# A change to a kernel

A Trainium2 kernel in raw Bass. Each change is traced through the code before it is run; then its result is given, and at the end why.

## The inputs

From the reference program:

~~~python
D_MODEL = 1024
BATCH = 1
SEQ = 256
DEPTH = 1
NORM_EPS = 1e-6
RWKV_HEAD = 64
RWKV_HEADS = D_MODEL // RWKV_HEAD
RWKV_DIM = RWKV_HEADS * RWKV_HEAD
DECAY_LORA = 64
ICLR_LORA = 64
GATE_LORA = 160
GN_EPS = 64e-5
RWKV_SPLIT = (RWKV_DIM, RWKV_DIM, RWKV_DIM, DECAY_LORA, ICLR_LORA, GATE_LORA)
RWKV_COLS = sum(RWKV_SPLIT)
NSA_HEAD = 64
NSA_HEADS = D_MODEL // NSA_HEAD
NSA_GROUPS = 4
NSA_HPG = NSA_HEADS // NSA_GROUPS
NSA_KV = NSA_GROUPS * NSA_HEAD
CMP_BLOCK = 32
CMP_STRIDE = 16
CMP_HIDDEN = 128
SLC_BLOCK = 64
N_SELECT = 16
WINDOW = 512
Q_BLOCK = 128
NSA_SPLIT = (NSA_HEADS * NSA_HEAD,) + (NSA_KV,) * 6 + (3 * NSA_HEADS,)
NSA_COLS = sum(NSA_SPLIT)
GATE_COLS = 2 * D_MODEL
IN_COLS = RWKV_COLS + NSA_COLS + GATE_COLS
D_FF = ((8 * D_MODEL // 3 + 255) // 256) * 256
CONV_W = 3
NEG_INF = -1e30
TINY = 1e-30
FORCE = 1e9
DEPTH_2 = 2
BLOCK = 128
EPS = 1e-6
HEAD_DIM = 64
SB_HEADS = 8
SW_HEADS = 8
SW_KV_HEADS = 2
SW_GROUP = SW_HEADS // SW_KV_HEADS
def setup_inputs(seed=0):
    out = dict(first_inputs(seed))
    for name, value in second_inputs(seed + 1).items():
        if name != "x":
            out[name + "_2"] = value
    return out
def setup_inputs(seed=0):
    import zlib
    import numpy as np
    out = dict(_drawn_inputs(seed))
    spreads = {}
    factors = {'rwkv_ln_b': 3.568,
     'cmp_pos_k': 8.0,
     'ffn_conv_b': 3.046,
     'attn_norm_2': 6.861,
     'ffn_norm_2': 4.414,
     'even_sinks_2': 8.0,
     'mla_q_norm_2': 8.0,
     'mla_kv_norm_2': 8.0,
     'final_norm_2': 2.842}
    for name, (base, spread) in spreads.items():
        noise = np.random.default_rng([zlib.crc32(name.encode()), seed]).standard_normal(out[name].shape)
        drawn = base * np.exp(spread * noise) if base else spread * noise
        out[name] = __import__('jax').numpy.asarray(drawn.astype(out[name].dtype))
    for name, factor in factors.items():
        out[name] = (out[name] * factor).astype(out[name].dtype)
    return out
~~~

## The kernel

This version passes the check below. Parts that the changes do not touch are left out, as marked.

~~~python
from contextlib import ExitStack
import math
import numpy as np
import concourse.bass as bass
from concourse import mybir
F32 = mybir.dt.float32
F32R = mybir.dt.float32r
I32 = mybir.dt.int32
ALU = mybir.AluOpType
ACT = mybir.ActivationFunctionType
AX = mybir.AxisListType.X
P = 128
S = 256
D = 1024
KT = D // P
NB = S // P
HD = 64
H = D // HD
PAIRS = H // 2
CH = 64
NC = S // CH
GROUPS = 4
HPG = H // GROUPS
N_CMP = (S - 32) // 16 + 1
SB_HEADS = 8
SW_HEADS = 8
Q_RANK, KV_RANK, ROPE = 384, 256, 32
F_FF = 2816
FT = F_FF // P
RING = 4
UNIT = 2048
# ... lines 32 to 34 left out
C_DECAY = math.exp(-0.5)
SCALE = HD ** -0.5
MLA_SCALE = (HD + ROPE) ** -0.5
KEYS = P + S
PLAN = [("lora", 1), ("rwkv", 16), ("nsa_q", 4), ("nsa_k", 4), ("nsa_v", 2), ("cmp", 2),
# ... lines 40 to 46 stand in the diff
for _name, _n in PLAN:
    U[_name] = N_UNITS
    N_UNITS += _n
CONST = [("ident", 128), ("headsum", 128), ("ones", 128), ("chunk", 256), ("tri", 128),
# ... lines 51 to 62 left out
N_SMALL = 0
# ... lines 64 to 71 left out
def build(nc, ins, out):
    weights, aux_d, const_d, small_d, rows_d, swbias_d, x_d, pos_d = ins
    with ExitStack() as ctx:
        def sb(name, shape, dt=F32):
            return ctx.enter_context(nc.sbuf_tensor(name, shape, dt))
        def sem(name):
            return ctx.enter_context(nc.semaphore(name))
        ps = [ctx.enter_context(nc.psum_tensor(f"ps{i}", [P, 512], F32)) for i in range(8)]
# ... lines 80 to 84 left out
        stat = sb("stat", [P, 20])
# ... lines 86 to 93 left out
            ring = region.enter_context(nc.sbuf_tensor("ring", [P, RING, UNIT], F32))
# ... lines 95 to 97 left out
            arena = region.enter_context(nc.sbuf_tensor("arena", [P, ARENA], F32))
        with ExitStack() as region:
# ... lines 100 to 104 left out
            region.enter_context(nc.sbuf_tensor("below_late", [P, LATE - 4 * UNIT], F32))
            late_r = region.enter_context(nc.sbuf_tensor("late_r", [P, 3, UNIT], F32R))
        sb("below_arena", [P, RING * UNIT + 3 * KT * S])
        w_hi, w_lo = sb("w_hi", [P, 2, UNIT], F32R), sb("w_lo", [P, 2, UNIT], F32R)
        h_hi, h_lo = sb("h_hi", [P, KT, S], F32R), sb("h_lo", [P, KT, S], F32R)
        a_hi, a_lo = sb("a_hi", [P, FT, S], F32R), sb("a_lo", [P, FT, S], F32R)
        top = [0]
        def carve(*shape):
            n = int(np.prod(shape))
            a = arena[:, top[0]:top[0] + n]
            top[0] += n
            assert top[0] <= ARENA, top[0]
            if len(shape) == 1:
                return a
            names = "abcd"[:len(shape)]
            pat = f"p ({' '.join(names)}) -> p {' '.join(names)}"
            return a.rearrange(pat, **{k: v for k, v in zip(names, shape)})
        def const(name):
            return cst[:, CO[name][0]:CO[name][1]]
        def small(name):
            return sml[:, SO[name][0]:SO[name][1]]
        ident = const("ident")
        headsum = const("headsum")
        ones = const("ones")
# ... lines 129 to 161 left out
        BK = carve(NC, 2, CH)
        AR = carve(NC, 2, CH)
        LR = [carve(2, NC, 2 * CH).rearrange("p h c (w t) -> p h c w t", w=2) for _ in range(2)]
        GR = [carve(NC, 2, CH) for _ in range(2)]
        SUV = [carve(NC, 2, CH) for _ in range(2)]
        BKT = [carve(NC, 2, CH) for _ in range(2)]
# ... lines 168 to 171 left out
        PQ = [carve(2, NC, CH) for _ in range(2)]
# ... lines 173 to 176 left out
        top[0] = first_top
# ... lines 178 to 194 left out
        top[0] = 4 * UNIT + 2 * (KT + FT) * S
# ... lines 196 to 198 left out
        top[0] = 4 * UNIT + 2 * KT * S
        qa, ka, qb = carve(8, S), carve(8, S), carve(8, S)
        kb = carve(2, S)
        va = carve(NB, 512)
        vb = carve(NB, P)
        swb = carve(8, S)
        beta = [carve(KEYS) for _ in range(2)]
# ... lines 206 to 218 stand in the diff
        x_in, ident_in, cst_in, first_sq, hT_ready, first_xn = map(sem, (
            "x_in", "ident_in", "cst_in", "first_sq", "hT_ready", "first_xn"))
        row_in = sem("row_in")
        phase = sem("phase")
        out_done = sem("out_done")
        phases = {}
        def phase_end(e):
            phases[id(e)] = phases.get(id(e), 0) + 1
            e.drain().then_inc(phase, 1)
            e.wait_ge(phase, 4 * phases[id(e)])
        def arrived(e, u, i=0, step=RING):
            assert step == RING
            e.wait_ge(slot_full[u % RING], 16 * (u // RING + 1) + 16 * i)
        norms = ["mix", "ffn0", "attn1", "ffn1", "attn2", "ffn2"]
        sq_ready = sem("sq_ready")
        root_ready = sem("root_ready")
        xn_ready = sem("xn_ready")
        tr_ready = sem("tr_ready")
        rows_mm, x_ready, row_sq, row_rstd, post_sq, post_rstd, xn_dve, xn_act, xT_mm, hi_out, lo_out = map(sem, (
# ... lines 238 to 240 left out
        lora_mm, lora_free, gates_tanh, lora_mix, lora_tanh, lora_ready, aux_in, eps_ready = map(sem, (
            "lora_mm", "lora_free", "gates_tanh", "lora_mix", "lora_tanh", "lora_ready", "aux_in", "eps_ready"))
        zrk_ready, zs_ready, mixed, kk2_ready, cum_ready, exp_ready, rk_ready, nrm_ready, bkar_ready = map(sem, (
# ... lines 244 to 263 left out
        b_staged, s_mm, max_ready, p_ready, t_mm, pt_ready, o_mm = map(sem, (
            "b_staged", "s_mm", "max_ready", "p_ready", "t_mm", "pt_ready", "o_mm"))
        gb_done, gb_ready, m_ready = map(sem, (
            "gb_done", "gb_ready", "m_ready"))
        ff_copied, ff_conv, ff_silu, ff_act = map(sem, (
            "ff_copied", "ff_conv", "ff_silu", "ff_act"))
        g_hi_ready, g_lo_ready, oa_ready, m_hi_ready, m_lo_ready = map(sem, (
            "g_hi_ready", "g_lo_ready", "oa_ready", "m_hi_ready", "m_lo_ready"))
        one_hi_p, one_hi_d, one_lo_d, one_lo_e = map(sem, (
            "one_hi_p", "one_hi_d", "one_lo_d", "one_lo_e"))
        w_hi_d, w_hi_p, w_lo_d, w_lo_p, h_hi_ready, act_split = map(sem, (
            "w_hi_d", "w_hi_p", "w_lo_d", "w_lo_p", "h_hi_ready", "act_split"))
        FU = FT + FT // 2
# ... lines 277 to 286 left out
            return ONE + 2 <= m < ONE + 10
        def pool_units(m):
            return sum(map(by_pool, range(m + 1)))
        def one_pair(m, k):
# ... lines 291 to 297 stand in the diff
        odd_first = (U["even_f"], U["mla_down"])
        def half_of(u0, m):
            return (m + (u0 in odd_first)) % 2
        def in_steps(e, step, tail=None):
# ... lines 302 to 306 left out
                        tail(j - 1, i)
            step(FT - 1, 0)
            if tail:
                tail(FT - 2, 0)
# ... lines 311 to 319 stand in the diff
        NSA0 = HEAD0
        a_scores, a_sig, a_max, a_exp, a_rec, a_w, a_p, a_t, a_pt, a_o, att_hi, att_lo = map(sem, (
            "a_scores", "a_sig", "a_max", "a_exp", "a_rec", "a_w", "a_p", "a_t", "a_pt", "a_o", "att_hi", "att_lo"))
        probs = [sc[:, 0, :], sc[:, 1, :], b_st[:, 0, :]]
        block = ctx.enter_context(nc.Block())
        @block.sync
        def _(sp):
# ... lines 327 to 329 left out
            for u in range(RING):
                sp.dma_start(ring[:, u, :], weights[u]).then_inc(slot_full[u], 16)
# ... lines 332 to 334 left out
            with sp.Fori(1, groups) as i:
                for j in range(RING):
                    sp.wait_ge(unit_done, i * RING + (j - RING + 1))
                    sp.dma_start(ring[:, j, :], weights[i * RING + j]).then_inc(slot_full[j], 16)
            for u in range(groups * RING, N_UNITS):
                sp.wait_ge(unit_done, u - RING + 1)
                sp.dma_start(ring[:, u % RING, :], weights[u]).then_inc(slot_full[u % RING], 16)
# ... lines 342 to 346 left out
        def _(pe):
# ... lines 348 to 437 left out
            def split_product(dst, pairs, first=True, last=True, before=None):
                for n, (l, r) in enumerate(pairs):
                    for a, b in ((0, 0), (0, 1), (1, 0)):
                        if before is not None and a == b:
                            before(n)
                        m = pe.matmul(dst, l[a], r[b], start=first and n == 0 and a == b,
                                      stop=last and n == len(pairs) - 1 and a == 1)
                return m
# ... lines 446 to 471 left out
            def unit_split(name, m):
                pe.wait_ge(w_lo_d, SPLIT[name] + m + 1)
                pe.wait_ge(w_lo_p, SPLIT[name] + m + 1)
            def split_f_unit(bank, name, m, before=None):
                unit_split(name, m)
                w = [t[:].rearrange("p s (k c) -> p s k c", k=KT) for t in (w_hi, w_lo)]
                for tile in range(2):
                    ins = split_product(bank[:, tile * S:(tile + 1) * S],
# ... lines 480 to 482 left out
                ins.then_inc(unit_done, 1)
            def out_rows(name, p0):
                w = [t[:].rearrange("p s (k c) -> p s k c", k=2) for t in (w_hi, w_lo)]
                for kt in range(KT):
                    for b in range(NB):
                        for hf in range(2):
                            if b == 0 and hf == 0:
                                pe.wait_ge(att_lo, p0 + kt + 1)
                                unit_split(name, kt // 2)
                            m = split_product(ps[4 + 2 * b + hf][:],
                                              [([t[:, kt, b * P:(b + 1) * P] for t in (h_hi, h_lo)],
                                                [t[:, kt // 2 % 2, kt % 2, hf * 512:(hf + 1) * 512] for t in w])],
                                              first=kt == 0, last=kt == KT - 1)
                            if kt == KT - 1:
                                m.then_inc(rows_mm, 1)
                            if kt % 2 and b and hf and kt < KT - 1:
# ... lines 499 to 511 stand in the diff
                        p_ready_of(s - 2)
                        if s >= 3:
                            pe.wait_ge(a_pt, t - 2)
                        for kt in range(3):
                            m = pe.transpose(ps[2][:, kt * P:(kt + 1) * P], probs[(s - 2) % 3][:, kt * P:(kt + 1) * P],
                                             ident)
                        m.then_inc(a_t, 1)
                    if s >= 6:
                        next(fill, None)
                    if s >= 3:
                        h = s - 3
                        pe.wait_ge(a_pt, t0 + h + 1)
                        if h % 2 == 0 and t0 + h >= 2:
                            pe.wait_ge(att_lo, (t0 + h) // 2)
                        o = ps[3][h % 2 * HD:(h % 2 + 1) * HD, 0:S]
                        pe.matmul(o, values(h, 0), pT[:, h % 2, 0:S], start=True, stop=False)
                        m = pe.matmul(o[:, P:S], values(h, 1), pT[:, h % 2, S:KEYS], start=False, stop=True)
                        if h % 2:
                            m.then_inc(a_o, 1)
                for _ in fill:
                    pass
# ... lines 533 to 934 left out
            def even_p(s):
                if s < SB_HEADS:
                    pe.wait_ge(a_w, s + 1)
                else:
                    pe.wait_ge(a_p, s - SB_HEADS + 1)
            def even_values(s, kt):
                if s < SB_HEADS:
                    return va[:, kt, s * HD:(s + 1) * HD]
                return vb[:, kt, (s - SB_HEADS) // 4 * HD:((s - SB_HEADS) // 4 + 1) * HD]
            heads_pipeline(0, even_scores, even_bank_free, even_p, even_values, out_rows("even_out", 0))
            normed(2)
            ffn_up(U["up1"], 1)
            ffn_down(1)
# ... lines 948 to 1006 stand in the diff
        @block.scalar
        def _(act):
            def high_half(m, first):
# ... lines 1010 to 1020 left out
            def take_mixer(n):
                act.wait_ge(unit_done, U["gate_b"] + n + 1)
                dst, f = (gbT, ACT.Tanh) if n < 4 else (mT, ACT.Copy)
                act.activation(dst[:, 2 * (n % 4):2 * (n % 4) + 2, :].rearrange("p a t -> p (a t)"), ps[6 + n % 2][:], f,
                               scale=0.5 if n < 4 else 1.0).then_inc(gb_done, 1)
# ... lines 1026 to 1035 left out
            def square_post(n_post):
                for q in range(4):
                    act.wait_ge(rows_mm, 4 * n_post + q + 1)
                    act.activation(xn[:, q // 2, (q % 2) * 512:(q % 2 + 1) * 512], ps[4 + q][:], ACT.Square,
                                   scale=1.0 / 32, accum_out=stat[:, 8 + q:9 + q]).then_inc(post_sq, 1)
            def square_x(r):
                for q in range(4):
                    act.wait_ge(x_ready, 4 * r + q + 1)
                    act.activation(xn[:, q // 2, (q % 2) * 512:(q % 2 + 1) * 512],
                                   x[:, q // 2, (q % 2) * 512:(q % 2 + 1) * 512], ACT.Square,
                                   scale=1.0 / 32, accum_out=stat[:, 12 + q:13 + q]).then_inc(row_sq, 1)
            def boundary(r, u_next, gain, n_post=None):
# ... lines 1048 to 1053 left out
                act.activation(xn[:, 1, 512:D], x[:, 1, 512:D], ACT.Copy,
                               scale=stat[:, 5:6]).then_inc(xn_act, 1)
# ... lines 1056 to 1068 left out
            def split_unit(u0, m, i=0):
                arrived(act, u0 + m, i)
                act.activation(w_hi[:, half_of(u0, m), WH:], ring[:, (u0 + m) % RING, WH:],
                               ACT.Copy).then_inc(w_hi_p, 1)
                act.activation(w_hi[:, half_of(u0, m), 0:WH], ring[:, (u0 + m) % RING, 0:WH],
                               ACT.Copy).then_inc(w_hi_d, 1)
# ... lines 1075 to 1083 left out
            def softmax_scale(t, j):
                act.wait_ge(a_rec, t + 1)
                act.activation(probs[j][:, 0:P], probs[j][:, 0:P], ACT.Copy, scale=am[:, j, 10:11])
                act.activation(probs[j][:, P:KEYS], probs[j][:, P:KEYS], ACT.Copy,
                               scale=am[:, j, 11:12]).then_inc(a_p, 1)
# ... lines 1089 to 1097 stand in the diff
                    split_unit(u0, m)
            def ffn_units(u0, body, tail=None):
                def step(j, i):
                    act.wait_ge(unit_done, u0 + 4 * i + j + 1)
                    split_unit(u0, j + 2, i)
# ... lines 1103 to 1107 left out
            def ffn_conv(u0):
# ... lines 1109 to 1111 left out
                def body(j, i):
                    act.wait_ge(ff_act, 4 + 4 * i + j - 1)
                    for a in range(2):
                        p = conv_p[:, 4 * i + j, 4 * a:4 * a + 4]
                        ins = act.activation(uc[j % 2][:, a, :], ps[j % 4][:, a * S:(a + 1) * S], ACT.Identity,
                                             scale=p[:, 2:3], bias=p[:, 3:4])
                    ins.then_inc(ff_copied, 1)
                ffn_units(u0, body, tail=silu)
            def ffn_silu(u0, n_ffn):
                def body(j, i):
                    act.wait_ge(ff_act, 4 + n_ffn * FT + 4 * i + j - 1)
# ... lines 1123 to 1133 left out
            for q in range(4):
                act.wait_ge(hT_ready, q + 1)
                for k in (2 * q, 2 * q + 1):
                    m = act.activation(g_hi[:, k, :], ps[4 + q][:, (k % 2) * S:(k % 2 + 1) * S], ACT.Copy,
                                       scale=small("g_mix")[:, k:k + 1])
# ... lines 1139 to 1314 left out
            for m in range(7):
                act.wait_ge(unit_done, U["even_f"] + m + 1)
                split_unit(U["even_f"], m + 2)
                src = ps[m % 2][0:HD, :].rearrange("p (a t) -> p a t", a=2)
                dst = (qa, qa, ka, ka, qb, qb, kb)[m]
                if m < 6:
                    act.activation(dst[0:HD, 4 * (m % 2):4 * (m % 2) + 4:2, :], src, ACT.Copy,
                                   scale=1.0 if m in (2, 3) else SCALE).then_inc(e_lo, 1)
                else:
                    act.activation(kb[0:HD, 0, :], src[:, 0, :], ACT.Copy).then_inc(e_lo, 1)
# ... lines 1325 to 1328 left out
            for s in range(H + 3):
                out_weights(U["even_out"], s)
                if s < SB_HEADS:
# ... lines 1332 to 1335 left out
                    act.activation(rest[s % 2], ps[s % 2][:, 0:KEYS], ACT.Sigmoid, scale=-1.0).then_inc(a_sig, 1)
# ... lines 1337 to 1342 left out
                    act.wait_ge(a_t, s - 1)
                    act.activation(pT[:, s % 2, :], ps[2][:, 0:KEYS], ACT.Copy).then_inc(a_pt, 1)
                if s >= 3 and s % 2 == 0:
                    out_high((s - 4) // 2)
# ... lines 1347 to 1384 stand in the diff
                    out_high(KT + (s - 4) // 2)
            boundary(4, U["up2"], small("g_ffn2")[:, KT:2 * KT])
            ffn_silu(U["up2"], 2)
            square_x(5)
        @block.vector
        def _(dve):
            def attention(N, n0, finish, sink=None, middle=None):
                for s in range(N + 2):
                    if s < N:
# ... lines 1394 to 1397 left out
                        else:
                            dve.wait_ge(b_staged, n0 + s // 2 + 1)
                            dve.sem_inc(apart, 1)
                            for a, b in ((0, P), (P, KEYS)):
                                dve.tensor_tensor_reduce(out=sc[:, j, a:b], in0=ps[j][:, a:b],
                                                         in1=b_st[:, s // 2 % 2, a:b],
                                                         scale=1.0, scalar=-3e38, op0=ALU.add, op1=ALU.max,
# ... lines 1405 to 1410 left out
                    if 1 <= s <= N:
# ... lines 1412 to 1414 left out
                        if middle is None:
                            dve.drain()
                            sums = mx[:, t % 2, 4:6]
                            if sink is not None:
                                dve.tensor_tensor(mx2[:, t % 2, 0:2], sums, mx[:, t % 2, 6:8], ALU.add)
                                dve.drain()
                                sums = mx2[:, t % 2, 0:2]
# ... lines 1422 to 1478 left out
            def first_half(u0, name, m, i=0):
                dve.wait_ge(w_hi_p, SPLIT[name] + 4 * i + m + 1)
                dve.tensor_tensor(w_lo[:, half_of(u0, m), WH:], ring[:, (u0 + m) % RING, WH:],
                                  w_hi[:, half_of(u0, m), WH:].bitcast(F32), ALU.subtract).then_inc(w_lo_p, 1)
            def second_half(u0, name, m, i=0):
                dve.wait_ge(w_hi_d, SPLIT[name] + 4 * i + m + 1)
                dve.tensor_tensor(w_lo[:, half_of(u0, m), 0:WH], ring[:, (u0 + m) % RING, 0:WH],
                                  w_hi[:, half_of(u0, m), 0:WH].bitcast(F32), ALU.subtract).then_inc(w_lo_d, 1)
            def split_unit(u0, name, m, i=0):
                first_half(u0, name, m, i)
                second_half(u0, name, m, i)
# ... lines 1490 to 1633 left out
            def masks(m):
# ... lines 1635 to 1642 left out
                for hh in range(2):
                    G = ps[4 + hh][:].rearrange("p (c w t) -> p c w t", c=NC, w=2)
# ... lines 1645 to 1918 left out
            rope = const("rope")
# ... lines 1920 to 1926 left out
            dve.tensor_copy(pos_n, rope_t)
            dve.drain()
            dve.tensor_copy(rope_t, pos_n)
            dve.drain()
# ... lines 1931 to 1980 stand in the diff
                    out_low(KT + (s - 4) // 2)
            add_rows(4)
            boundary(4, U["up2"], "ffn2", small("g_ffn2")[:, KT:2 * KT])
            ffn_act(U["up2"], 2)
            add_rows(5)
            dve.wait_ge(row_in, 48)
            for b in range(NB):
                dve.wait_ge(row_rstd, 10 + b + 1)
                for hf in range(2):
                    cols = slice(hf * 512, (hf + 1) * 512)
# ... lines 1991 to 1993 left out
        def _(pool):
            def ffn_units(n_ffn):
                def split_act(j, i):
                    m = 4 * i + j
                    pool.wait_ge(ff_act, 4 + n_ffn * FT + m + 1)
                    pool.sem_inc(apart, 1)
                    pool.tensor_copy(a_hi[:, m, :], act_f[:, j % 2, :])
                    pool.drain()
                    pool.tensor_tensor(a_lo[:, m, :], act_f[:, j % 2, :], a_hi[:, m, :].bitcast(F32),
                                       ALU.subtract).then_inc(act_split, 1)
# ... lines 2004 to 2121 left out
            pool.dma_start(grow[:], rows_d[0:1, :].broadcast_to((P, D))).then_inc(row_in, 16)
# ... lines 2123 to 2128 left out
            pool.dma_start(grow[:], rows_d[1:2, :].broadcast_to((P, D))).then_inc(row_in, 16)
# ... lines 2130 to 2132 left out
            pool.dma_start(grow[:], rows_d[2:3, :].broadcast_to((P, D))).then_inc(row_in, 16)
            pool.dma_start(pos_i[:], pos_d.broadcast_to((P, S))).then_inc(rope_pos, 16)
            pool.dma_start(swb, swbias_d).then_inc(swb_in, 16)
            phase_end(pool)
            for m in range(4):
                split_whole(U["even_out"], "even_out", m)
            root_x(2)
# ... lines 2140 to 2148 stand in the diff
            ffn_units(2)
            root_x(5)
def _tiles(w, c0, c1):
    return w[:, c0:c1].reshape(w.shape[0] // P, P, c1 - c0).transpose(1, 0, 2)
def _constants():
# ... lines 2154 to 2180 left out
    rope = np.zeros((P, 3), np.float32)
    rope[HD:, 0] = np.tile(freq, 4)
# ... lines 2183 to 2192 left out
def _layout(v):
    cols = lambda a: a.reshape(-1, P).T
    w_in = v["w_in"][0]
    q0 = 3360
    kc, vc, ks, vs, kw, vw, gl, ga, gb = 4384, 4640, 4896, 5152, 5408, 5664, 5920, 5968, 6992
    units = []
    def fm(w, *ranges):
        units.append(np.concatenate([_tiles(w, a, b) for a, b in ranges], 2).reshape(P, UNIT))
# ... lines 2201 to 2238 left out
    half = ROPE // 2
    swap = np.concatenate([w[:, :r0], np.zeros((D, HD), np.float32), w[:, r0:],
                           w[:, r0 + half:], w[:, r0:r0 + half]], 1)
    for n in range(3):
# ... lines 2243 to 2254 stand in the diff
    assert weights.shape == (N_UNITS, P, UNIT), weights.shape
    aux = np.zeros((P, PAIRS, AUX), np.float32)
    heads = lambda a: a.reshape(-1, PAIRS, P)
    aux[0:64, :, 0:128] = heads(v["rwkv_w2"][0])
# ... lines 2259 to 2266 left out
    small = np.zeros((P, N_SMALL), np.float32)
# ... lines 2268 to 2285 left out
    table = v["rel_bias_table_2"][_bucket(rel)]
# ... lines 2287 to 2307 left out
~~~

## The check

Each version is built for the chip and then run in the instruction-level simulator with its race detector on. The run must end, and the outputs must be finite and agree with the reference within bounds. A version can fail by a data race, a semaphore race, a deadlock, NaN or inf, wrong values, a read of memory that it has not written, or a refusal by the build. The simulator fills memory that was never written with NaN and refuses most reads of bytes that still belong to an earlier tile.

## Change 1, to the kernel above

~~~diff
--- before.py
+++ after.py
@@ -40,7 +40,7 @@
         ("gate_b", 4), ("branch_a", 4), ("branch_b", 4), ("w_out", 4), ("up0", FT), ("down0", FT // 2),
         ("even_f", 6), ("even_kv", 1), ("even_v", 2), ("even_out", 4),
         ("up1", FT), ("down1", FT // 2),
-        ("mla_down", 3), ("mla_uq", 4), ("mla_uk", 1), ("mla_uv", 1), ("mla_out", 4),
+        ("mla_down", 3), ("mla_uq", 3), ("mla_uk", 1), ("mla_uv", 1), ("mla_uq3", 1), ("mla_out", 4),
         ("up2", FT), ("down2", FT // 2)]
 U = {}
 N_UNITS = 0
@@ -206,13 +206,18 @@
         rest = [carve(KEYS) for _ in range(2)]
         left = [carve(KEYS + 2) for _ in range(2)]
         top[0] = 4 * UNIT + 2 * KT * S
-        qm, kmT = carve(H, S), carve(H, S)
+        top[0] += 5 * S
+        qm, q_table = carve(H, S), carve(S)
+        assert top[0] == 4 * UNIT + 2 * KT * S + FT * S, top[0]
+        top[0] += 5 * S
+        kmT = carve(H, S)
         vm = carve(NB, D)
-        cq, ckv, kr = carve(3, S), carve(2, S), carve(S)
+        rt = vm[:, 0, 0:512].rearrange("p (a t) -> p a t", a=2)
+        ckv, kr = carve(2, S), carve(S)
         csq = carve(5, S)
-        rstd_f = carve(2, S)
-        posf, ang, rope_t, rope_q, rt = carve(S), carve(S), carve(S), carve(S), carve(2, S)
-        pos_n = carve(S).bitcast(I32)
+        m_stat = carve(8)
+        posf, ang, rope_t = carve(S), carve(S), carve(S)
+        pos_n, rope_q = posf.bitcast(I32), ang
         slot_full = [sem(f"slot_full{i}") for i in range(RING)]
         unit_done = sem("unit_done")
         params_in = sem("params_in")
@@ -291,7 +296,7 @@
             return [t.rearrange("p (k c) -> p k c", k=k) for t in (one_hi(m), one_lo(m))]
         SPLIT = {}
         n_split = 0
-        for name, n in (("ffn0", FU), ("even", 9), ("even_out", 4), ("ffn1", FU), ("mla", 3), ("mla_out", 4),
+        for name, n in (("ffn0", FU), ("even", 9), ("even_out", 4), ("ffn1", FU), ("mla", 9), ("mla_out", 4),
                         ("ffn2", FU)):
             SPLIT[name] = n_split
             n_split += n
@@ -311,9 +316,11 @@
                 tail(FT - 1, 0)
         WH = UNIT // 2
         e_lo, e_hi = map(sem, ("e_lo", "e_hi"))
-        m_ev, m_sq, m_sum, m_root, m_norm, rope_ready, q_lo, q_hi, kr_ready, k_lo, k_hi, rope_in = map(sem, (
-            "m_ev", "m_sq", "m_sum", "m_root", "m_norm", "rope_ready", "q_lo", "q_hi", "kr_ready", "k_lo", "k_hi",
-            "rope_in"))
+        m_mm, m_sums, m_root, m_norm, rope_ready, rope_in, rank_hi, rank_lo, qv_out, kv_out, kr_ready, kr_all = map(sem, (
+            "m_mm", "m_sums", "m_root", "m_norm", "rope_ready", "rope_in", "rank_hi", "rank_lo", "qv_out", "kv_out",
+            "kr_ready", "kr_all"))
+        MLA_MM = {name: n + 1 for n, name in enumerate((
+            "q0", "sums", "q2", "spread", "q4", "k0", "k1", "k2", "v00", "v01", "v10", "q6"))}
         apart = sem("apart")
         swb_in, rope_pos, final_ready = map(sem, ("swb_in", "rope_pos", "final_ready"))
         HEAD0 = 2
@@ -499,13 +506,15 @@
                                 m.then_inc(unit_done, 1)
                             yield
                 pe.drain().then_inc(unit_done, 1)
-            def heads_pipeline(t0, scores, bank_free, p_ready_of, values, fill):
+            def heads_pipeline(t0, scores, bank_free, p_ready_of, values, fill, early=iter(())):
                 for s in range(H + 3):
                     t = t0 + s
                     if s < H:
                         if s >= 2:
                             bank_free(s - 2)
                         scores(s, ps[s % 2]).then_inc(a_scores, 1)
+                    for _ in range(2):
+                        next(early, None)
                     if s >= 6:
                         next(fill, None)
                     if 2 <= s < H + 2:
@@ -948,59 +957,79 @@
             normed(3)
             for m in range(3):
                 split_f_unit(ps[m], "mla", m, input_ready(3) if m == 0 else None)
-            pe.wait_ge(m_sq, 1)
-            for k in range(3):
-                pe.matmul(ps[4][:, 0:S], ones, csq[:, k, :], start=k == 0, stop=k == 2)
-            for k in range(2):
-                m = pe.matmul(ps[4][:, S:2 * S], ones, csq[:, 3 + k, :], start=k == 0, stop=k == 1)
-            m.then_inc(m_sum, 1)
-            pe.wait_ge(m_norm, 1)
-            for h in range(H):
-                if h >= 2:
-                    pe.wait_ge(q_lo, h - 1)
-                    pe.wait_ge(q_hi, h - 1)
-                u = U["mla_uq"] + h // 4
-                arrived(pe, u)
-                w = ring[:, u % RING, 0:1536].rearrange("p (k c) -> p k c", k=3)
-                for k in range(3):
-                    m = pe.matmul(ps[6 + h % 2][:, 0:S], w[:, k, (h % 4) * P:(h % 4 + 1) * P], cq[:, k, :],
-                                  start=k == 0, stop=k == 2)
-                if h % 4 == 3:
-                    m.then_inc(unit_done, 1)
-                    pe.drain().then_inc(m_ev, 1)
-                else:
-                    m.then_inc(m_ev, 1)
-            u = U["mla_uk"]
-            arrived(pe, u)
-            w = ring[:, u % RING, :].rearrange("p (k c) -> p k c", k=2)
-            for t in range(8):
-                if t >= 2:
-                    pe.wait_ge(k_lo, t - 1)
-                    pe.wait_ge(k_hi, t - 1)
-                for k in range(2):
-                    m = pe.matmul(ps[t % 2][:, 0:S], w[:, k, t * P:(t + 1) * P], ckv[:, k, :], start=k == 0, stop=k == 1)
-                if t == 7:
-                    m.then_inc(unit_done, 1)
-                    pe.drain().then_inc(m_ev, 1)
-                else:
-                    m.then_inc(m_ev, 1)
-            u = U["mla_uv"]
-            arrived(pe, u)
-            w = ring[:, u % RING, :].rearrange("p (k c) -> p k c", k=2)
-            for b in range(NB):
-                for hf in range(2):
-                    for k in range(2):
-                        m = pe.matmul(ps[2 + 2 * b + hf][:], ckv[:, k, b * P:(b + 1) * P],
-                                      w[:, k, hf * 512:(hf + 1) * 512], start=k == 0, stop=k == 1)
-            m.then_inc(unit_done, 1)
-            phase_end(pe)
+            def mla_weights(m, keys, cols):
+                unit_split("mla", m)
+                return [t[:, (m + 1) % 2, 0:keys * cols].rearrange("p (k c) -> p k c", k=keys) for t in (w_hi, w_lo)]
+            def uq_pair(p, bank):
+                w = mla_weights(3 + p // 2 if p < 6 else 8, 3, 512)
+                for h in (2 * p, 2 * p + 1):
+                    mm = split_product(bank[:, (h % 2) * S:(h % 2 + 1) * S],
+                                       [([t[:, k, (h % 4) * P:(h % 4 + 1) * P] for t in w],
+                                         [t[:, k, :] for t in (a_hi, a_lo)]) for k in range(3)])
+                    if h % 2:
+                        mm.then_inc(unit_done if p % 2 else m_mm, 1)
+                    yield
+            def uv_half(hf, b, bank, signal):
+                w = mla_weights(7, 2, 1024)
+                split_product(bank[:], [([t[:, 3 + k, b * P:(b + 1) * P] for t in (a_hi, a_lo)],
+                                         [t[:, k, hf * 512:(hf + 1) * 512] for t in w])
+                                        for k in range(2)]).then_inc(signal, 1)
+            pe.wait_ge(rank_lo, 3)
+            for p, bank in enumerate((6, 7, 3, 0, 1, 2)):
+                if p == 2:
+                    pe.wait_ge(m_sums, 1)
+                    for grp, keys in ((0, range(3)), (1, range(3, 5))):
+                        for b in range(NB):
+                            for k in keys:
+                                mm = pe.matmul(ps[4][:, 4 * grp + 2 * b:4 * grp + 2 * b + 2],
+                                               csq[:, k, b * P:(b + 1) * P], ones[:, 0:2],
+                                               start=k == keys[0], stop=k == keys[-1])
+                    mm.then_inc(m_mm, 1)
+                if p == 4:
+                    pe.wait_ge(m_root, 1)
+                    for c in range(4):
+                        mm = pe.matmul(ps[5][:, c * P:(c + 1) * P], m_stat[:, 2 * c:2 * c + 1].broadcast_to((P, P)),
+                                       ident, start=True, stop=True)
+                    mm.then_inc(m_mm, 1)
+                if p == 5:
+                    pe.wait_ge(kr_ready, 1)
+                for _ in uq_pair(p, ps[bank]):
+                    pass
+            pe.wait_ge(rank_lo, 4)
+            w = mla_weights(6, 2, 1024)
+            for i in range(4):
+                if i >= 2:
+                    pe.wait_ge(qv_out, i - 1)
+                for t in (2 * i, 2 * i + 1):
+                    mm = split_product(ps[4 + i][:, (t % 2) * S:(t % 2 + 1) * S],
+                                       [([a[:, k, t * P:(t + 1) * P] for a in w],
+                                         [a[:, 3 + k, :] for a in (a_hi, a_lo)]) for k in range(2)])
+                mm.then_inc(m_mm if i < 3 else unit_done, 1)
+            pe.wait_ge(qv_out, 6)
+            uv_half(0, 0, ps[3], m_mm)
+            uv_half(0, 1, ps[2], m_mm)
+            def late_units():
+                pe.wait_ge(kv_out, 4)
+                uv_half(1, 0, ps[4], m_mm)
+                yield
+                uv_half(1, 1, ps[5], unit_done)
+                yield
+                yield from uq_pair(6, ps[6])
+                yield from uq_pair(7, ps[7])
             def mla_scores(h, bank):
-                q, k = qm[0:HD + ROPE, h, :], kmT[0:HD + ROPE, h, :]
+                pe.wait_ge(qv_out, 6 if h < 12 else h // 2 + 3)
+                pe.wait_ge(kv_out, 4)
+                pe.wait_ge(kr_all, 16)
+                q, k = qm[:, h, :], kmT[:, h, :]
                 pe.matmul(bank[:, 0:P], q[:, 0:P], k[:, 0:P], start=True, stop=True)
                 return pe.matmul(bank[:, P:KEYS], q[:, P:S], k, start=True, stop=True)
+            def mla_values(h, kt):
+                pe.wait_ge(kv_out, 5 + h // 8)
+                pe.wait_ge(qv_out, 7 + h // 8)
+                return vm[:, kt, h * HD:(h + 1) * HD]
             heads_pipeline(H, mla_scores, lambda h: pe.wait_ge(a_max, SW_HEADS + h + 1),
-                           lambda h: pe.wait_ge(a_p, SW_HEADS + h + 1),
-                           lambda h, kt: vm[:, kt, h * HD:(h + 1) * HD], out_rows("mla_out", KT))
+                           lambda h: pe.wait_ge(a_p, SW_HEADS + h + 1), mla_values, out_rows("mla_out", KT),
+                           late_units())
             normed(4)
             ffn_up(U["up2"], 2)
             ffn_down(2)
@@ -1089,9 +1118,11 @@
             def out_high(p):
                 act.wait_ge(a_o, p + 1)
                 act.activation(h_hi[:, p % KT, :], ps[3][:, 0:S], ACT.Copy).then_inc(att_hi, 1)
-            def out_weights(u0, s):
-                if s in (0, 1):
-                    split_unit(u0, s)
+            def out_weights(u0, s, s0=0):
+                if s in (s0, s0 + 1):
+                    if s == s0:
+                        act.wait_ge(unit_done, u0)
+                    split_unit(u0, s - s0)
                 if s in (9, 13):
                     m = (s - 1) // 4
                     act.wait_ge(unit_done, u0 + m - 1)
@@ -1347,38 +1378,61 @@
             boundary(2, U["up1"], small("g_ffn2")[:, 0:KT])
             ffn_silu(U["up1"], 1)
             boundary(3, U["mla_down"], small("g_attn2")[:, KT:2 * KT])
-            for m in range(3):
-                act.wait_ge(unit_done, U["mla_down"] + m + 1)
-                if m == 0:
-                    split_unit(U["mla_down"], 2)
-                for t in range(2):
-                    k = 2 * m + t
-                    if k == 5:
-                        continue
-                    dst = cq[:, k, :] if k < 3 else ckv[:, k - 3, :]
-                    act.activation(dst, ps[m][:, t * S:(t + 1) * S], ACT.Copy)
-                    e_ = act.activation(csq[:, k, :], ps[m][:, t * S:(t + 1) * S], ACT.Square)
-            e_.then_inc(m_sq, 1)
-            act.wait_ge(m_sum, 1)
-            act.activation(rstd_f[:, 0, :], ps[4][:, 0:S], ACT.Sqrt, bias=stat[:, 7:8], scale=1.0 / Q_RANK)
-            act.activation(rstd_f[:, 1, :], ps[4][:, S:2 * S], ACT.Sqrt, bias=stat[:, 7:8],
-                           scale=1.0 / KV_RANK).then_inc(m_root, 1)
+            def square_rank(k, m, t):
+                act.activation(csq[:, k, :], ps[m][:, t * S:(t + 1) * S], ACT.Square,
+                               scale=(Q_RANK if k < 3 else KV_RANK) ** -0.5)
+            down = U["mla_down"]
+            act.wait_ge(unit_done, down + 1)
+            split_unit(down, 2)
+            for k in range(2):
+                square_rank(k, 0, k)
+                ins = act.activation(a_hi[:, k, :], ps[0][:, k * S:(k + 1) * S], ACT.Copy,
+                                     scale=small("g_q")[:, k:k + 1])
+            ins.then_inc(rank_hi, 1)
             act.wait_ge(rope_in, 1)
             act.activation(rope_t, ang, ACT.Sin).then_inc(rope_ready, 1)
-            for h in range(H):
-                act.wait_ge(m_ev, h + 1)
-                act.activation(qm[0:HD, h, :], ps[6 + h % 2][0:HD, 0:S], ACT.Copy, scale=MLA_SCALE).then_inc(q_lo, 1)
-            for t in range(8):
-                act.wait_ge(m_ev, H + t + 1)
-                act.activation(kmT[0:HD, 2 * t, :], ps[t % 2][0:HD, 0:S], ACT.Copy).then_inc(k_lo, 1)
-            act.wait_ge(unit_done, U["mla_uv"] + 1)
-            for hf in range(2):
-                act.activation(vm[:, 0, hf * 512:(hf + 1) * 512], ps[2 + hf][:], ACT.Copy)
-            phase_end(act)
+            act.wait_ge(unit_done, down + 2)
+            square_rank(2, 1, 0)
+            act.activation(ckv[:, 0, :], ps[1][:, S:2 * S], ACT.Copy, scale=small("g_kv")[:, 0:1])
+            square_rank(3, 1, 1)
+            act.activation(a_hi[:, 2, :], ps[1][:, 0:S], ACT.Copy, scale=small("g_q")[:, 2:3]).then_inc(rank_hi, 1)
+            split_unit(down, 3)
+            act.wait_ge(unit_done, down + 3)
+            split_unit(down, 4)
+            act.activation(ckv[:, 1, :], ps[2][:, 0:S], ACT.Copy, scale=small("g_kv")[:, 1:2])
+            square_rank(4, 2, 0)
+            act.drain().then_inc(m_sums, 1)
+            act.wait_ge(m_mm, MLA_MM["sums"])
+            act.activation(m_stat, ps[4][:, 0:8], ACT.Copy).then_inc(m_sums, 1)
+            act.wait_ge(unit_done, down + 4)
+            split_unit(down, 5)
+            act.wait_ge(unit_done, down + 5)
+            split_unit(down, 6)
+            act.wait_ge(m_norm, 1)
+            act.activation(a_hi[:, 3:5, :].rearrange("p k t -> p (k t)"), ckv.rearrange("p k t -> p (k t)"),
+                           ACT.Copy).then_inc(rank_hi, 1)
+            act.wait_ge(unit_done, down + 6)
+            split_unit(down, 7)
+            for i in range(4):
+                if i < 3:
+                    act.wait_ge(m_mm, MLA_MM[f"k{i}"])
+                else:
+                    act.wait_ge(unit_done, U["mla_uk"] + 1)
+                for odd in range(2):
+                    ins = act.activation(kmT[0:HD, 4 * i + odd:4 * i + 4:2, :],
+                                         ps[4 + i][odd * HD:(odd + 1) * HD, :].rearrange("p (a t) -> p a t", a=2),
+                                         ACT.Copy)
+                ins.then_inc(kv_out, 1)
+            split_unit(down, 8)
+            act.wait_ge(m_mm, MLA_MM["v00"])
+            act.activation(vm[:, 0, 0:512], ps[3][:], ACT.Copy).then_inc(kv_out, 1)
             for s in range(H + 3):
-                out_weights(U["mla_out"], s)
+                out_weights(U["mla_out"], s, 3)
                 if s < H:
                     softmax_exp(SW_HEADS + s, s % 3)
+                if s == 1:
+                    act.wait_ge(m_mm, MLA_MM["v10"])
+                    act.activation(vm[:, 0, 512:D], ps[4][:], ACT.Copy).then_inc(kv_out, 1)
                 if 0 < s <= H:
                     softmax_scale(SW_HEADS + s - 1, (s - 1) % 3)
                 if s >= 3 and s % 2 == 0:
@@ -1931,50 +1985,78 @@
             for part in TWO_PI:
                 dve.scalar_tensor_tensor(ang, rope_t, -part, ang, ALU.mult, ALU.add)
                 dve.drain()
-            dve.tensor_scalar(rope_q[:, 0:1], rope[:, 1:2], 2 * math.pi, None, ALU.mult)
+            dve.tensor_scalar(m_stat[:, 0:1], rope[:, 1:2], 2 * math.pi, None, ALU.mult)
             dve.drain()
-            dve.tensor_scalar(ang, ang, rope_q[:, 0:1], None, ALU.add)
+            dve.tensor_scalar(ang, ang, m_stat[:, 0:1], None, ALU.add)
             dve.drain()
             dve.tensor_scalar(ang, ang, 3.1415925, -3.1415925, ALU.min, ALU.max).then_inc(rope_in, 1)
-            split_unit(U["mla_down"], "mla", 2)
-            dve.wait_ge(m_root, 1)
-            dve.reciprocal(rstd_f, rstd_f)
-            dve.drain()
-            for k in range(3):
-                dve.scalar_tensor_tensor(cq[:, k, :], cq[:, k, :], small("g_q")[:, k:k + 1], rstd_f[:, 0, :],
-                                         ALU.mult, ALU.mult)
+            def low_rank_part(k, m, t):
+                dve.wait_ge(rank_hi, k // 2 + 1)
+                dve.scalar_tensor_tensor(a_lo[:, k, :], ps[m][:, t * S:(t + 1) * S], small("g_q")[:, k:k + 1],
+                                         a_hi[:, k, :].bitcast(F32), ALU.mult, ALU.subtract).then_inc(rank_lo, 1)
+            def take_queries(p, bank):
+                if p % 2:
+                    dve.wait_ge(unit_done, (U["mla_uq"] + p // 2 if p < 6 else U["mla_uq3"]) + 1)
+                else:
+                    dve.wait_ge(m_mm, MLA_MM[f"q{p}"])
+                dve.tensor_tensor(qm[:, 2 * p:2 * p + 2, :], ps[bank][:].rearrange("p (a t) -> p a t", a=2),
+                                  q_table.unsqueeze(1).broadcast_to((P, 2, S)), ALU.mult).then_inc(qv_out, 1)
+            down = U["mla_down"]
+            split_unit(down, "mla", 2)
             for k in range(2):
-                m = dve.scalar_tensor_tensor(ckv[:, k, :], ckv[:, k, :], small("g_kv")[:, k:k + 1], rstd_f[:, 1, :],
-                                             ALU.mult, ALU.mult)
-            m.then_inc(m_norm, 1)
+                low_rank_part(k, 0, k)
             dve.wait_ge(rope_ready, 1)
             dve.tensor_scalar(rope_t, rope_t, rope[:, 2:3], None, ALU.mult)
             dve.drain()
             dve.tensor_scalar(rope_q, rope_t, MLA_SCALE, None, ALU.mult)
             dve.drain()
-            def rotate(dst, src, table):
-                dve.tensor_tensor(rt[HD:HD + ROPE, 0, :], src[HD:HD + ROPE], table[HD:HD + ROPE], ALU.mult)
-                dve.tensor_tensor(rt[HD:HD + ROPE, 1, :], src[HD + ROPE:P], table[HD + ROPE:P], ALU.mult)
-                dve.drain()
-                return dve.tensor_tensor(dst, rt[HD:HD + ROPE, 0, :], rt[HD:HD + ROPE, 1, :], ALU.add)
-            rotate(kr[HD:HD + ROPE], ps[2][:, S:2 * S], rope_t).then_inc(kr_ready, 1)
-            for h in range(H):
-                dve.drain()
-                dve.wait_ge(m_ev, h + 1)
-                rotate(qm[HD:HD + ROPE, h, :], ps[6 + h % 2][:, 0:S], rope_q).then_inc(q_hi, 1)
-            for t in range(8):
-                dve.wait_ge(m_ev, H + t + 1)
-                dve.tensor_copy(kmT[0:HD, 2 * t + 1, :], ps[t % 2][HD:P, 0:S]).then_inc(k_hi, 1)
-            dve.wait_ge(unit_done, U["mla_uv"] + 1)
-            for hf in range(2):
-                dve.tensor_copy(vm[:, 1, hf * 512:(hf + 1) * 512], ps[4 + hf][:])
-            phase_end(dve)
+            dve.memset(rope_q[0:HD], MLA_SCALE)
+            low_rank_part(2, 1, 0)
+            split_unit(down, "mla", 3)
+            dve.wait_ge(unit_done, down + 3)
+            dve.wait_ge(m_sums, 1)
+            rotated = ps[2][:, S:2 * S]
+            for half_ in range(2):
+                dve.tensor_tensor(rt[HD:HD + ROPE, half_, :], rotated[HD + half_ * ROPE:HD + (half_ + 1) * ROPE],
+                                  rope_t[HD + half_ * ROPE:HD + (half_ + 1) * ROPE], ALU.mult)
+            dve.drain()
+            for half_ in range(2):
+                ins = dve.tensor_tensor(kr[HD + half_ * ROPE:HD + (half_ + 1) * ROPE], rt[HD:HD + ROPE, 0, :],
+                                        rt[HD:HD + ROPE, 1, :], ALU.add)
+            ins.then_inc(kr_ready, 1)
+            split_unit(down, "mla", 4)
+            split_unit(down, "mla", 5)
+            dve.wait_ge(m_mm, MLA_MM["spread"])
+            dve.tensor_tensor(ckv, ckv, ps[5][:, S:2 * S].unsqueeze(1).broadcast_to((P, 2, S)),
+                              ALU.mult).then_inc(m_norm, 1)
+            dve.tensor_tensor(q_table, rope_q, ps[5][:, 0:S], ALU.mult)
+            first_half(down, "mla", 6)
+            dve.wait_ge(rank_hi, 3)
+            dve.tensor_tensor(a_lo[:, 3:5, :], ckv, a_hi[:, 3:5, :].bitcast(F32), ALU.subtract).then_inc(rank_lo, 1)
+            second_half(down, "mla", 6)
+            dve.drain()
+            take_queries(0, 6)
+            take_queries(1, 7)
+            take_queries(2, 3)
+            first_half(down, "mla", 7)
+            take_queries(3, 0)
+            second_half(down, "mla", 7)
+            take_queries(4, 1)
+            take_queries(5, 2)
+            dve.wait_ge(m_mm, MLA_MM["v01"])
+            dve.tensor_copy(vm[:, 1, 0:512], ps[2][:]).then_inc(qv_out, 1)
+            split_unit(down, "mla", 8)
             for s in range(H + 3):
                 if s < H:
                     dve.wait_ge(a_scores, H + s + 1)
                     softmax_max(s % 3, ps[s % 2], const("causal")[:, 0:P], const("causal")[:, P:KEYS])
                 if 0 < s <= H:
                     softmax_sum(SW_HEADS + s - 1, (s - 1) % 3)
+                if s == 1:
+                    dve.wait_ge(unit_done, U["mla_uv"] + 1)
+                    dve.tensor_copy(vm[:, 1, 512:D], ps[5][:]).then_inc(qv_out, 1)
+                if s in (3, 4):
+                    take_queries(s + 3, s + 3)
                 if 2 <= s < H + 2:
                     take_pT(H + s - 2, s % 2)
                 if s >= 3 and s % 2 == 0:
@@ -2140,9 +2222,12 @@
             ffn_units(1)
             root_x(3)
             pool.wait_ge(kr_ready, 1)
-            for h in range(H):
-                pool.tensor_copy(kmT[HD:HD + ROPE, h, :], kr[HD:HD + ROPE])
-            phase_end(pool)
+            pool.dma_start(kmT[HD:P], kr[HD:P].unsqueeze(1).broadcast_to((HD, H, S))).then_inc(kr_all, 16)
+            pool.wait_ge(m_sums, 2)
+            pool.sem_inc(apart, 1)
+            pool.tensor_scalar(m_stat, m_stat, 1e-6, None, ALU.add)
+            pool.drain()
+            pool.tensor_tensor(m_stat, m_stat, stat[:, 16:17].broadcast_to((P, 8)), ALU.pow).then_inc(m_root, 1)
             for m in range(4):
                 split_whole(U["mla_out"], "mla_out", m)
             root_x(4)
@@ -2243,12 +2328,13 @@
         fm(swap, (n * 256, (n + 1) * 256))
     w = v["mla_w_uq_2"][0].reshape(Q_RANK, H, HD + ROPE)
     w = np.concatenate([w, w[:, :, HD + half:], w[:, :, HD:HD + half]], 2).reshape(Q_RANK, H * P)
-    for n in range(4):
-        t = _tiles(w, n * 512, (n + 1) * 512).reshape(P, -1)
-        units.append(np.concatenate([t, np.zeros((P, UNIT - t.shape[1]), np.float32)], 1))
+    uq = [_tiles(w, n * 512, (n + 1) * 512).reshape(P, -1) for n in range(4)]
+    uq = [np.concatenate([t, np.zeros((P, UNIT - t.shape[1]), np.float32)], 1) for t in uq]
     w = v["mla_w_ukv_2"][0].reshape(KV_RANK, H, 2 * HD)
+    units.extend(uq[:3])
     units.append(_tiles(w[:, :, :HD].reshape(KV_RANK, D), 0, D).reshape(P, UNIT))
     units.append(_tiles(w[:, :, HD:].reshape(KV_RANK, D), 0, D).reshape(P, UNIT))
+    units.append(uq[3])
     tm(v["mla_w_o_2"][0], 0, D, 2)
     ffn(up[1], F_FF, v["ffn_w_down_2"][1])
     weights = np.stack(units)
~~~

### Trace

1. The diff, in order.
 - PLAN: `mla_uq` goes from 4 to 3, and `mla_uq3` comes after `mla_uv`. The unit total is unchanged.
 - Arena: `qm`, `q_table`, `kmT`, `vm`, `rt`, `ckv`, `kr`, `csq` and `m_stat` are recarved around `a_hi`/`a_lo`; `pos_n` and `rope_q` become aliases.
 - SPLIT "mla" goes from 3 to 9; there are new semaphores and the `MLA_MM` table.
 - `heads_pipeline` gains `early`.
 - The PE, ACT, DVE and Pool MLA sections are rewritten and one `phase_end` is removed on each. `out_weights` gains `s0` and a wait.
 - `_layout` moves the last uq unit.

2. Arena, in units of S after `4 * UNIT + 2 * KT * S`. The skip is 0–5, `qm` 5–21, `q_table` 21–22. FT is 22, so the assert holds and `a_hi[0:5]` stays free. The second skip is 22–27 (`a_lo[0:5]`), `kmT` 27–43, `vm` 43–51, `ckv` 51–53, `kr` 53, `csq` 54–59, then 8 words, then three tables. The end is 8192+4096+62·256+8 = 28168 words, against 27648 before. ARENA's value is left out, so its assert cannot be evaluated.

3. Do the aliases destroy live data? `rope_q` is `ang`: ACT's Sin reads `ang` before `rope_ready`, and DVE writes `rope_q` after waiting on it. `m_stat[:, 0:1]` is a DVE temporary until `rope_in`; ACT waits for `rope_in` before it later writes `m_stat`. `rt` lies in `vm[:, 0, 0:512]`. DVE finishes with it before `kr_ready`, PE waits for that at p=5, and ACT writes `vm` only after v00. These close. `posf`'s last use before `pos_n` is in left-out lines.

4. Does `m_mm` match its table? PE order: p0 →1, sums →2, p2 →3, spread →4, p4 →5, k0..k2 →6..8, v00 →9, v01 →10, then in `late_units` v10 →11 and q6 →12. `MLA_MM` lists exactly that. Odd pairs, k3, v11 and p7 raise `unit_done`: uq units 3, 4, 5, then uk, uv, uq3. `_layout` emits `uq[:3]`, uk, uv, `uq[3]`, the same order.

5. Weight halves. ACT splits 0 and 1 at the boundary, then 2..8; DVE does likewise, with 6 and 7 in halves. That makes nine, matching SPLIT. Unit m overwrites the half of m-2: split 3 follows `down + 2`, split 4 `down + 3`, 5 `down + 4`, 6 `down + 5`, 7 `down + 6`, and 8 follows the `mla_uk` wait. PE reads half `(m + 1) % 2`, which is `half_of` for `mla_down`. `mla_out` 0 and 1 take the halves of units 7 and 8 after `act.wait_ge(unit_done, u0)`. Closed.

6. Is there a cycle? PE p0 needs `rank_lo` 3 and unit 3. DVE reaches both through `rank_hi` 1, `rope_ready`, `rank_hi` 2 and split 3, none of which needs p0. PE p2 needs ACT's drained `m_sums` 1, which follows `down + 3`. ACT then needs sums (2), and Pool needs `kr_ready` and `m_sums` 2. PE p4 needs `m_root`. DVE split 5 needs ACT split 5, after `down + 4` (p1). DVE spread gives `m_norm`; ACT then raises `rank_hi` 3 and DVE `rank_lo` 4. ACT split 6 precedes its `m_norm` wait, so DVE's `first_half` of 6 is met. Split 7 needs p5, which needs only `kr_ready` and unit 5. No cycle.

7. PSUM banks. ps0 and ps1: DVE's low parts wait for `rank_hi`, raised after ACT's reads of that bank, and PE rewrites after `rank_lo` 3. ps2: ACT reads the left half before `m_sums` 1, DVE reads the right half after it, and PE rewrites after `kr_ready`. The Trainium skill's page on PSUM calls even two engines' reads of one bank and quadrant a collision, so `dve.wait_ge(m_sums, 1)` is what closes this. ps4 is free after `m_root`, ps5 after `rank_lo` 4 (behind `q_table` on DVE's FIFO). ps6 and ps7 follow `qv_out` 1 and 2; ps3 and ps2 for uv follow `qv_out` 6.

8. Accumulation in ps4 and ps5: several groups share a bank with separate starts. The skill's PSUM page says a start clears the bits of the whole bank on the quadrants it writes, harming a group still open there. Here each k loop ends before the next column group starts, so finished data stays.

9. `late_units` takes two nexts per head step: s=0 runs v10 and v11, s=1 runs heads 12 and 13, s=2 runs heads 14 and 15. ps4–ps6 are free by `kv_out` 4 and ps7 likewise. DVE takes v11 at s=1 (`qv_out` 8), q6 at s=3 (9), q7 at s=4 (10). `mla_scores` asks 9 for h=12 and 10 for h=14; `mla_values` asks 7 or 8, and `kv_out` 5 or 6 (v10 is 6). ACT's s=3 wait for `u0` is met by PE's s=2. `out_rows` writes ps4–ps7 only after `att_lo`, which comes from `out_low` at s=4, after `take_queries(7, 7)`. Closed.

10. At s=9 ACT waits for `unit_done` `u0 + 1`, eight fills. PE makes two per step from s=6, so the eighth falls in s=9 after head 7's transpose, whose `a_p` ACT gave at s=8. Met. In `even_out` the added wait covers only units PE issues before its heads.

11. Values. Square with scale `rank**-0.5` sums to the mean. `m_stat` columns 0, 2, 4, 6 hold q block 0, q block 1, kv block 0, kv block 1. A broadcast column times `ident` spreads token n's value to every partition, giving ps5 `0:S` for q and `S:2S` for kv. That fits `q_table` and `ckv`. `a_hi` carries gain without rstd for q; `q_table` supplies rstd and scale. `rope_q[0:HD]` is set to MLA_SCALE. The exponent in `stat[:, 16:17]` is set in left-out lines.

12. Rotation: `qm` rows 64–95 are q·cos, rows 96–127 swapped q·signed sin, and `kr` repeats the rotated key in both 32-row halves. The 128-row dot product is therefore the rotated score. `kmT` rows 64–127 come from the DMA, guarded by `kr_all` 16; rows 0–63 come from ACT. Slice `4 * i + odd:4 * i + 4:2` gives heads 4i+odd and 4i+2+odd, matching tiles 2i and 2i+1. Every row of `qm` and `kmT` is written before a score.

13. DVE dependences: `rope_q`'s memset is followed by the rotation's `dve.drain()` before `q_table` reads it; `q_table` is followed by a drain before `take_queries`; `ckv` to `a_lo` passes through `m_norm` and `rank_hi` 3. Two-SBUF-input operands share a quadrant (`rt` at 64 in both; full tiles at 0). Pool touches only SBUF. Legal.

14. All four engines drop one `phase_end`, so the 4-per-phase count stays even. The `kmT` DMA over ffn1's `a_lo` rows waits for `kr_ready`, which follows the down units and so PE's end of ffn1.

15. No fault appears in the printed lines. The riskiest access is DVE reading ps2's rotated half beside ACT's reads, closed by `m_sums` 1. What remains open is ARENA, `stat[:, 16:17]` and the left-out start of the rope code. The forecast is a pass.

Verdict before the run: it passes the check (chance of passing: 77 in 100).

### Result

The version passed the check. It also gave the right result on a Trainium2 chip.

## Why change 1 passed

A near version failed with a data race:

~~~text
RaceCondition: Single-core race (core 0)
WRITE(arena) without proper synchronization with prior op READ(a_lo) which is PE instruction #7362, but this WRITE is only synchronized with PE instructions through #7333. The current op is SDMA packets on SWDGE queue 0 (qPoolDynamic) engines 0,1,2,3,4,5,6,7,8,9,10,11,12,13,14,15 (#6 on engine 0).
Prior Instruction I-7264 :  PE Matmult out=[dt.float32@ps7_set+256:[[512, 128], [1, 256]]] in=[dt.float32r@a_lo_set:[[5632, 128], [1, 256]], dt.float32r@w_hi_set+384:[[4096, 128], [1, 128]]] start_tensor_calc=False stop_tensor_calc=False tile_size=(128, 128) tile_position=(0, 0) 
[cut]
~~~

From that version to this one:

~~~diff
--- before.py
+++ after.py
@@ -207,12 +207,16 @@
         left = [carve(KEYS + 2) for _ in range(2)]
         top[0] = 4 * UNIT + 2 * KT * S
-        qm, kmT = carve(H, S), carve(H, S)
+        top[0] += 5 * S
+        qm, q_table = carve(H, S), carve(S)
+        assert top[0] == 4 * UNIT + 2 * KT * S + FT * S, top[0]
+        top[0] += 5 * S
+        kmT = carve(H, S)
         vm = carve(NB, D)
+        rt = vm[:, 0, 0:512].rearrange("p (a t) -> p a t", a=2)
         ckv, kr = carve(2, S), carve(S)
         csq = carve(5, S)
-        q_table = carve(S)
         m_stat = carve(8)
-        posf, ang, rope_t, rope_q, rt = carve(S), carve(S), carve(S), carve(S), carve(2, S)
-        pos_n = carve(S).bitcast(I32)
+        posf, ang, rope_t = carve(S), carve(S), carve(S)
+        pos_n, rope_q = posf.bitcast(I32), ang
         slot_full = [sem(f"slot_full{i}") for i in range(RING)]
         unit_done = sem("unit_done")
@@ -1982,7 +1986,7 @@
                 dve.scalar_tensor_tensor(ang, rope_t, -part, ang, ALU.mult, ALU.add)
                 dve.drain()
-            dve.tensor_scalar(rope_q[:, 0:1], rope[:, 1:2], 2 * math.pi, None, ALU.mult)
+            dve.tensor_scalar(m_stat[:, 0:1], rope[:, 1:2], 2 * math.pi, None, ALU.mult)
             dve.drain()
-            dve.tensor_scalar(ang, ang, rope_q[:, 0:1], None, ALU.add)
+            dve.tensor_scalar(ang, ang, m_stat[:, 0:1], None, ALU.add)
             dve.drain()
             dve.tensor_scalar(ang, ang, 3.1415925, -3.1415925, ALU.min, ALU.max).then_inc(rope_in, 1)
~~~

The easiest place to break was the overlay of `qm` and `kmT` on `a_hi` and `a_lo`, whose first five rows hold the rank vectors until the last uq units. In units of S past `4 * UNIT + 2 * KT * S`, `a_hi` covers 0 to 22 and `a_lo` 22 to 44. The two `top[0] += 5 * S` lines, with the assert between them, skip 0 to 5 and 22 to 27. `qm` then covers `a_hi` rows 5 to 20, `q_table` row 21, and `kmT` `a_lo` rows 5 to 20.

The near version carved `qm, kmT = carve(H, S), carve(H, S)` with no skip, so `kmT` covered 16 to 32: heads 6 to 10 lay on `a_lo[0:5]`. The message names a DMA write to `arena` and PE's read of `a_lo` row 0 (#7362, while the write is ordered with PE only through #7333). That read has ps7+256 as output and `w_hi` at +384, so it is head 3 in `uq_pair(1, ...)`. The DMA is likely the `kmT[HD:P]` broadcast, which waits for `kr_ready`; that follows `down + 3`, not the uq products. In the passing version the same DMA and wait remain, but its bytes miss those rows. The same layout also put `qm` heads 0 to 4 on `a_hi[0:5]`; not run separately. The rule comes from the message and the carve arithmetic.

The trace in hindsight. The forecast was right. Step 2 decided it: its offsets show `a_hi[0:5]` and `a_lo[0:5]` left free, and its 28168 and 27648 words recount correctly. Step 14 added that `kr_ready` orders the `kmT` DMA after ffn1's reads of the rows it covers. Step 15 ranked the ps2 reads as the riskiest access, while the near version broke at the overlay that step 2 had closed. Steps 2, 3 and 11 left open the size of ARENA, the last use of `posf`, and the exponent in `stat[:, 16:17]`. The build and the right values settle all three for this version.

To carry over. When a carve is laid over split operand buffers that stay live, add up the offsets and check that each new buffer misses the rows the PE still reads, or that a wait on those reads precedes its first write, DMA writes included.
